# A change to a kernel

A Trainium2 kernel in Tile. Each change is traced through the code before it is run; then its result is given, and at the end why.

## The inputs

From the reference program:

~~~python
D_MODEL = 1024
BATCH = 1
SEQ = 1024
DEPTH = 1
D_MIX = D_MODEL
D_RWKV = D_MIX // 2
D_CONV = D_MIX - D_RWKV
HEAD_DIM = 64
N_RWKV_HEADS = D_RWKV // HEAD_DIM
N_CONV_GROUPS = D_CONV // HEAD_DIM
W_LORA = 32
A_LORA = 32
V_LORA = 32
G_LORA = 96
CONV_WIDTH = 31
FFN_CONV_WIDTH = 3
D_FF = 2816
GLU_COLS = 2 * D_CONV
RWKV_COLS = 3 * D_RWKV + W_LORA + A_LORA + G_LORA
COLS_FIRST = GLU_COLS + RWKV_COLS
COLS_REST = COLS_FIRST + V_LORA
RMS_EPS = 1e-6
LN_EPS = 1e-5
GN_EPS = 64e-5
kernel_name = "rwkv7_conformer_hymba_convffn_trunk"
_drawn_inputs = setup_inputs
def setup_inputs(seed: int = 0) -> dict:
    key = jax.random.key(seed)
    ks = iter(jax.random.split(key, 40))
    f32 = jnp.float32
    def nrm(shape, scale):
        return jax.random.normal(next(ks), shape, f32) * scale
    def unif(shape, lo, hi):
        return jax.random.uniform(next(ks), shape, f32, lo, hi)
    L, Lr = DEPTH, DEPTH - 1
    return {
        "x": nrm((BATCH, SEQ, D_MODEL), 1.0),
        "w_in_first": nrm((D_MODEL, COLS_FIRST), D_MODEL ** -0.5),
        "mu_first": unif((RWKV_COLS,), 0.0, 1.0),
        "w_in_rest": nrm((Lr, D_MODEL, COLS_REST), D_MODEL ** -0.5),
        "mu_rest": unif((Lr, RWKV_COLS + V_LORA), 0.0, 1.0),
        "vres_v0": nrm((Lr, D_RWKV), 0.5),
        "vres_up": nrm((Lr, V_LORA, D_RWKV), 0.1),
        "decay_w0": unif((L, D_RWKV), -6.0, 1.0),
        "decay_up": nrm((L, W_LORA, D_RWKV), 0.1),
        "iclr_a0": nrm((L, D_RWKV), 0.5),
        "iclr_up": nrm((L, A_LORA, D_RWKV), 0.1),
        "gate_up": nrm((L, G_LORA, D_RWKV), G_LORA ** -0.5),
        "k_k": 0.85 + nrm((L, D_RWKV), 0.05),
        "k_a": 1.0 + nrm((L, D_RWKV), 0.05),
        "r_k": nrm((L, N_RWKV_HEADS, HEAD_DIM), 0.1),
        "lnx_g": 1.0 + nrm((L, D_RWKV), 0.05),
        "lnx_b": nrm((L, D_RWKV), 0.01),
        "cconv_w": nrm((L, CONV_WIDTH, D_CONV), CONV_WIDTH ** -0.5),
        "cconv_b": nrm((L, D_CONV), 0.01),
        "cln_g": 1.0 + nrm((L, D_CONV), 0.05),
        "cln_b": nrm((L, D_CONV), 0.01),
        "w_out": nrm((L, D_MIX, D_MODEL), D_MIX ** -0.5),
        "norm_pre_mix": 1.0 + nrm((L, D_MODEL), 0.05),
        "norm_post_mix": 1.0 + nrm((L, D_MODEL), 0.05),
        "norm_pre_ffn": 1.0 + nrm((L, D_MODEL), 0.05),
        "norm_post_ffn": 1.0 + nrm((L, D_MODEL), 0.05),
        "ffn_up": nrm((L, D_MODEL, 2 * D_FF), D_MODEL ** -0.5),
        "ffn_conv_w": nrm((L, FFN_CONV_WIDTH, 2 * D_FF), FFN_CONV_WIDTH ** -0.5),
        "ffn_conv_b": nrm((L, 2 * D_FF), 0.01),
        "ffn_down": nrm((L, D_FF, D_MODEL), D_FF ** -0.5),
    }
def setup_inputs(seed=0):
    import zlib
    import numpy as np
    out = dict(_drawn_inputs(seed))
    spreads = {}
    factors = {'decay_up': 3.732, 'lnx_b': 8.0, 'cconv_b': 4.803, 'cln_b': 8.0, 'ffn_conv_b': 7.022}
    for name, (base, spread) in spreads.items():
        noise = np.random.default_rng([zlib.crc32(name.encode()), seed]).standard_normal(out[name].shape)
        drawn = base * np.exp(spread * noise) if base else spread * noise
        out[name] = __import__('jax').numpy.asarray(drawn.astype(out[name].dtype))
    for name, factor in factors.items():
        out[name] = (out[name] * factor).astype(out[name].dtype)
    return out
~~~

## The kernel

This version passes the check below.

~~~python
import math
from contextlib import ExitStack, contextmanager
from types import SimpleNamespace
import numpy as np
import concourse.bacc as bacc
import concourse.bass as bass
import concourse.mybir as mybir
import concourse.tile as tile
from concourse.bass_utils import run_bass_kernel_spmd
F32 = mybir.dt.float32
F32R = mybir.dt.float32r
BF16 = mybir.dt.bfloat16
AF = mybir.ActivationFunctionType
ALU = mybir.AluOpType
AX = mybir.AxisListType
PSUM = bass.MemoryType.PSUM
DRAM = bass.MemoryType.DRAM
P = 128
SEQ = 1024
D = 1024
KT = D // P
HALF = 512
QUARTER = 256
CH = 64
NCH = QUARTER // CH
NH = 8
D_RWKV = 512
D_CONV = 512
W_LORA = 32
A_LORA = 32
G_LORA = 96
CONV_W = 31
D_FF = 2816
FT = D_FF // P
GLU = 2 * D_CONV
RMS_EPS = 1e-6
LN_EPS = 1e-5
GN_EPS = 64e-5
DECAY = math.exp(-0.5)
POOL_LO = 4
WB = (2, 2, 2)
BUFS = {"rk": 4, "v": 2, "gd": 1, "pt": 6, "l8": 5, "cb": 6, "r": 3,
        "bvg": 2, "mixr": 1, "co": 6, "c": 4, "cacc": 1, "t2": 2, "ct": 1}
PRIO = {"rwkv": 1000, "norm": 200000, "conv": 300000, "proj": 400000}
PARAMS = [
    ("mu_r", 4), ("mu_k", 4), ("mu_v", 4), ("mu_wa", 1), ("mu_g", 1),
    ("k_k", 4), ("k_a", 4), ("r_k", 4), ("lnx_g", 4), ("lnx_b", 4),
    ("w0", 4), ("a0", 4), ("cb", 4), ("cln_g", 4), ("cln_b", 4),
    ("pre_mix", 8), ("pre_ffn", 8), ("cw", 4 * CONV_W),
    ("fw", 3 * 2 * FT), ("fb", 2 * FT),
]
POFF = {}
_o = 0
for _n, _c in PARAMS:
    POFF[_n] = _o
    _o += _c
NPAR = _o
CONSTS = [("ident", 128), ("blk", 128), ("mask", 65), ("scan", 256)]
COFF = {}
_o = 0
for _n, _c in CONSTS:
    COFF[_n] = (_o, _o + _c)
    _o += _c
NCONST = _o
def constants():
    c = np.zeros((P, NCONST), np.float32)
    def put(name, v):
        c[:, COFF[name][0]:COFF[name][1]] = v
    i = np.arange(P)
    put("ident", np.eye(P))
    put("blk", (i[:, None] // 64) == (i[None, :] // 64))
    put("mask", (i[:, None] % CH) <= np.arange(-1, CH)[None, :])
    put("scan", (np.arange(QUARTER) % CH != 0)[None, :])
    return c
class Trunk:
    def __init__(self, ctx, tc, a):
        self.ctx, self.tc, self.nc, self.a = ctx, tc, tc.nc, a
        self.at = dict(PRIO)
        self.n = self.nw = 0
        self.pool_lo = 0
    def nm(self, s):
        self.n += 1
        return f"{s}_{self.n}"
    @contextmanager
    def stream(self, name):
        old, self.tc.cur_priority = self.tc.cur_priority, self.at[name]
        yield
        self.at[name], self.tc.cur_priority = self.tc.cur_priority, old
    def bank(self, tag="pb"):
        return self.psum.tile([P, 512], F32, tag=tag, bufs=self.banks[tag], name=self.nm(tag))
    def tl(self, tag, shape, dt=F32):
        return self.mix.tile(shape, dt, tag=tag, bufs=BUFS[tag], name=self.nm(tag))
    def par(self, name, j, n=P):
        c = POFF[name] + j
        return self.params[:n, c:c + 1]
    def con(self, name):
        return self.const[:, COFF[name][0]:COFF[name][1]]
    def mm(self, out, lhsT, rhs, start=True, stop=True, skip=False):
        return self.nc.tensor.matmul(out, lhsT, rhs, start=start, stop=stop, skip_group_check=skip)
    def after(self, i, first):
        self.tc.add_manual_dep(
            i.ins, first.ins.name,
            mybir.DependencyInfo(mybir.DependencyClass.NoSync, mybir.DependencyReason.DATA),
            reason="the bank's first matmul clears it")
    def transpose(self, out, in_, n=P):
        self.nc.tensor.transpose(out, in_, self.con("ident")[:n, :n])
    def rstd(self, out, ssum, scale, eps, tag="var"):
        n = out.shape[1]
        v = self.small.tile([P, 8], F32, tag=tag, name=self.nm("var"))
        self.nc.vector.tensor_scalar(v[:, :n], ssum, scale, eps, ALU.mult, ALU.add)
        self.nc.gpsimd.tensor_tensor(out, v[:, :n], self.mhalf[:, :n], ALU.pow)
    def split(self, hi, lo, src, pool=False):
        self.nc.scalar.copy(hi, src)
        eng = self.nc.gpsimd if pool else self.nc.vector
        eng.tensor_tensor(lo, src, hi.bitcast(F32), ALU.subtract)
    def weight(self, src, shape):
        with self.tc.high_priority():
            raw = self.wp.tile(shape, F32, tag="wr", bufs=WB[0], name=self.nm("wr"))
            self.nc.sync.dma_start(raw, src)
            hi = self.wp.tile(shape, F32R, tag="wh", bufs=WB[1], name=self.nm("wh"))
            lo = self.wp.tile(shape, F32R, tag="wl", bufs=WB[2], name=self.nm("wl"))
            self.nw += 1
            self.split(hi, lo, raw, self.nw % 4 < self.pool_lo)
        return hi, lo
    def setup(self):
        nc, tc, ctx, a = self.nc, self.tc, self.ctx, self.a
        pool = lambda name, **kw: ctx.enter_context(tc.tile_pool(name=name, bufs=1, **kw))
        self.cp = pool("const")
        self.small = ctx.enter_context(tc.tile_pool(name="small", bufs=4))
        self.wp = ctx.enter_context(tc.tile_pool(name="wp", bufs=1))
        self.hp = ctx.enter_context(tc.tile_pool(name="hp", bufs=2 * KT))
        self.dp = pool("dram", space=DRAM)
        cp = self.cp
        self.params = cp.tile([P, NPAR], F32, name="params")
        nc.sync.dma_start(self.params, a["params"])
        self.const = cp.tile([P, NCONST], F32, name="const")
        nc.sync.dma_start(self.const, a["consts"])
        self.mhalf = cp.tile([P, 8], F32, name="mhalf")
        nc.gpsimd.memset(self.mhalf, -0.5)
        self.mixd = self.dp.tile([SEQ, D], F32, name="mixd")
        self.x1d = self.dp.tile([SEQ, D], F32, name="x1d")
        self.ssq = cp.tile([P, 8, 4], F32, name="ssq")
    def setup_mixer(self, ctx):
        nc, tc, a = self.nc, self.tc, self.a
        pool = lambda name, bufs=1: ctx.enter_context(tc.tile_pool(name=name, bufs=bufs))
        cp = pool("mconst")
        self.mix = pool("mix")
        self.psum = ctx.enter_context(tc.tile_pool(name="psum", bufs=1, space=PSUM))
        self.banks = {"pb": 2, "pn": 1, "pe": 2}
        self.xs = [self.psum.tile([P, 512], F32, name=f"xs{g}") for g in range(2)]
        self.dw = cp.tile([P, 1024], F32, name="dw")
        self.Y = self.psum.tile([P, 512], F32, name="Y")
        self.lora = cp.tile([P, 2, D_RWKV], F32, name="lora")
        nc.sync.dma_start(self.lora, a["lora"])
        n = POFF["k_k"]
        self.omu = cp.tile([P, n], F32, name="omu")
        nc.vector.tensor_scalar(self.omu, self.params[:, :n], -1.0, 1.0, ALU.mult, ALU.add)
        ka = POFF["k_a"]
        self.hw0 = cp.tile([P, 8], F32, name="hw0")
        nc.vector.tensor_scalar(self.hw0, self.params[:, POFF["w0"]:POFF["w0"] + 8], 0.5, None, ALU.mult)
        self.ka = cp.tile([P, 8], F32, name="ka")
        ka = self.params[:, POFF["k_a"]:POFF["k_a"] + 4]
        nc.vector.tensor_scalar(self.ka[:, 0:4], ka, 0.5, None, ALU.mult)
        nc.vector.tensor_scalar(self.ka[:, 4:8], ka, -0.5, 1.0, ALU.mult, ALU.add)
        cw = self.params[:, POFF["cw"]:POFF["cw"] + 4 * CONV_W]
        nc.vector.tensor_scalar(cw, cw, 0.5, None, ALU.mult)
        self.carry = cp.tile([P, n], F32, name="carry")
        self.ccarry = cp.tile([P, 4, CONV_W - 1], F32, name="ccarry")
    def channels(self, rows, gname, hs, toks):
        nc = self.nc
        n = len(rows) * P
        per = 512 // n
        for k0 in range(0, KT, per):
            ps = self.bank("pn")
            for i in range(per):
                k = k0 + i
                for t, row in enumerate(rows):
                    o = (k % 4) * P
                    self.transpose(ps[:, i * n + t * P:i * n + (t + 1) * P], row[k // 4][:, o:o + P])
            for i in range(per):
                g = self.par(gname, k0 + i)
                hi, lo = hs[k0 + i]
                pv = ps[:, i * n:(i + 1) * n]
                nc.scalar.activation(hi[:, toks], pv, AF.Copy, scale=g)
                nc.vector.scalar_tensor_tensor(lo[:, toks], pv, g, hi[:, toks].bitcast(F32), ALU.mult, ALU.subtract)
    def pairs(self, what):
        return [tuple(self.hp.tile([P, HALF], F32R, tag="h", name=self.nm(what)) for _ in range(2))
                for _ in range(KT)]
    def norm_rows(self, h, rows):
        nc = self.nc
        for t, row in enumerate(rows):
            rs = slice(h * HALF + t * P, h * HALF + (t + 1) * P)
            ss = self.small.tile([P, 4], F32, tag="ss", name=self.nm("ss"))
            for j in range(2):
                nc.sync.dma_start(row[j], self.a["x"][rs, j * 512:(j + 1) * 512])
                junk = self.tl("pt", [P, 512])
                nc.scalar.activation(junk, row[j], AF.Square, accum_out=ss[:, j:j + 1])
            nc.vector.tensor_tensor(ss[:, 2:3], ss[:, 0:1], ss[:, 1:2], ALU.add)
            self.rstd(ss[:, 3:4], ss[:, 2:3], 1.0 / D, RMS_EPS)
            for j in range(2):
                nc.scalar.activation(row[j], row[j], AF.Copy, scale=ss[:, 3:4])
    def project(self, src, m, hs):
        ps = self.bank()
        for j in range(2):
            wh, wl = self.weight(src[j], [P, 4, m])
            for kk in range(4):
                hi, lo = hs[4 * j + kk]
                first, last = j == 0 and kk == 0, j == 1 and kk == 3
                self.mm(ps[:m], wh[:, kk], hi, start=first, stop=False)
                self.mm(ps[:m], wh[:, kk], lo, start=False, stop=False)
                self.mm(ps[:m], wl[:, kk], hi, start=False, stop=last)
        return ps
    def shift(self, ps, out, mu, h, n=P):
        nc = self.nc
        m = self.params[:n, mu:mu + 1]
        with self.tc.high_priority():
            nc.scalar.activation(out, ps[:n], AF.Copy, scale=self.omu[:n, mu:mu + 1])
            if h == 1:
                nc.vector.scalar_tensor_tensor(
                    out[:, 0:1], self.carry[:n, mu:mu + 1], m, out[:, 0:1], ALU.mult, ALU.add)
            else:
                nc.vector.tensor_copy(self.carry[:n, mu:mu + 1], ps[:n, HALF - 1:HALF])
            nc.vector.scalar_tensor_tensor(
                out[:, 1:], ps[:n, :HALF - 1], m, out[:, 1:], ALU.mult, ALU.add)
    def wa_in(self, h, hs, st):
        nc = self.nc
        ps = self.project(self.a["w_wa"], 64, hs)
        wa = self.dw[0:64, 0:HALF]
        self.shift(ps, wa, POFF["mu_wa"], h, 64)
        nc.scalar.activation(wa[:W_LORA], wa[:W_LORA], AF.Tanh)
        st["wa"] = wa
    def gate_in(self, h, hs, st):
        nc = self.nc
        ps = self.project(self.a["w_g"], G_LORA, hs)
        g = self.tl("gd", [G_LORA, HALF])
        self.shift(ps, g, POFF["mu_g"], h, G_LORA)
        nc.scalar.activation(g, g, AF.Tanh, scale=0.5)
        nc.vector.tensor_scalar(g, g, 0.5, 0.5, ALU.mult, ALU.add)
        st["g"] = g
    def rkv_in(self, h, hs, st, name):
        name, pp = name
        j = "rkv".index(name)
        t = self.tl("v" if name == "v" else "rk", [P, 2, HALF])
        for l in range(2):
            i = 4 * j + 2 * pp + l
            self.shift(self.project(self.a["w_in"][i], P, hs), t[:, l], POFF["mu_r"] + i, h)
        st[name, pp] = t
    def glu_in(self, h, hs, st, i):
        nc, a = self.nc, self.a
        ps2 = self.project(a["w_in"][16 + i], P, hs)
        c = self.tl("c", [P, CONV_W - 1 + HALF])
        with self.tc.high_priority():
            nc.scalar.activation(c[:, CONV_W - 1:], ps2, AF.Tanh, scale=0.5)
        ps1 = self.project(a["w_in"][12 + i], P, hs)
        if h == 0:
            nc.gpsimd.memset(c[:, :CONV_W - 1], 0.0)
        else:
            nc.gpsimd.tensor_copy(c[:, :CONV_W - 1], self.ccarry[:, i])
        with self.tc.high_priority():
            nc.vector.scalar_tensor_tensor(c[:, CONV_W - 1:], c[:, CONV_W - 1:], 1.0, ps1, ALU.add, ALU.mult)
        if h == 0:
            nc.gpsimd.tensor_copy(self.ccarry[:, i], c[:, HALF:])
        st["c", i] = c
    def conv(self, st, i, pool=False):
        nc = self.nc
        c, co = st["c", i], self.tl("co", [P, HALF])
        st["co", i] = co
        w = lambda j: self.par("cw", i * CONV_W + j)
        nc.scalar.activation(co, c[:, :HALF], AF.Identity, scale=w(0), bias=self.par("cb", i))
        for j in range(1, CONV_W):
            if pool:
                t = self.tl("ct", [P, HALF])
                nc.scalar.activation(t, c[:, j:j + HALF], AF.Copy, scale=w(j))
                nc.gpsimd.tensor_tensor(co, co, t, ALU.add)
                continue
            nc.vector.scalar_tensor_tensor(co, c[:, j:j + HALF], w(j), co, ALU.mult, ALU.add)
    def conv_norm(self, st):
        nc = self.nc
        co = [st["co", i] for i in range(4)]
        for t in range(4):
            sl = slice(t * P, (t + 1) * P)
            ps = self.bank("pn")
            for i in range(4):
                self.transpose(ps[:, i * P:(i + 1) * P], co[i][:, sl])
            bs = self.small.tile([P, 6], F32, tag="cs", name=self.nm("bs"))
            nc.vector.bn_stats(bs, ps)
            mv = self.small.tile([P, 4], F32, tag="cs", name=self.nm("mv"))
            nc.vector.bn_aggr(mv[:, 0:2], bs)
            self.rstd(mv[:, 2:3], mv[:, 1:2], 1.0, LN_EPS, "cv")
            xn = self.tl("t2", [P, D_CONV])
            nc.vector.tensor_scalar(xn, ps, mv[:, 0:1], mv[:, 2:3], ALU.subtract, ALU.mult)
            ps = self.bank("pn")
            for i in range(4):
                self.transpose(ps[:, i * P:(i + 1) * P], xn[:, i * P:(i + 1) * P])
            for i in range(4):
                nc.scalar.activation(co[i][:, sl], ps[:, i * P:(i + 1) * P], AF.Silu,
                                     bias=self.par("cln_b", i), scale=self.par("cln_g", i))
    def elementwise(self, q, st):
        nc = self.nc
        off = (q % 2) * QUARTER
        tok = slice(off, off + QUARTER)
        w3 = lambda t: t.rearrange("p l (c t) -> p l c t", c=NCH)
        flat = lambda t: t.rearrange("p l t -> p (l t)")
        temp = lambda: self.tl("pt", [P, 2, QUARTER])
        halves = [slice(l * QUARTER, (l + 1) * QUARTER) for l in range(2)]
        w = SimpleNamespace(off=off, st=st, GD=[], bon=[], R=[], CB=[], bv=[])
        w.GE = self.small.tile([P, NCH, NH], F32, tag="GE", bufs=2, name=self.nm("GE"))
        w.AR, w.BK = (self.tl("l8", [P, 4, NCH, 2, CH]) for _ in range(2))
        kks = []
        for pp in range(2):
            k, kk = st["k", pp][:, :, tok], temp()
            ss = self.bank("pe")
            for l in range(2):
                nc.scalar.activation(kk[:, l], k[:, l], AF.Square, scale=self.par("k_k", 2 * pp + l))
            self.mm(ss, self.con("blk"), flat(kk))
            nc.vector.tensor_scalar(flat(kk), ss, 1e-24, None, ALU.max)
            kks.append(kk)
        for kk in kks:
            nc.scalar.activation(kk, kk, AF.Ln)
        for kk in kks:
            nc.scalar.activation(kk, kk, AF.Exp, scale=-0.5)
        for pp in range(2):
            r, k = (st[n, pp][:, :, tok] for n in "rk")
            ar, bk = w.AR[:, 2 * pp:2 * pp + 2], w.BK[:, 2 * pp:2 * pp + 2]
            kk, sg, aa, e = kks[pp], temp(), temp(), temp()
            wf, av = self.bank("pe"), self.bank("pe")
            for l in range(2):
                p = 2 * pp + l
                cs = slice(p * P, (p + 1) * P)
                so = halves[l]
                self.mm(wf[:, so], self.lora[:W_LORA, 0, cs], st["wa"][:W_LORA, tok])
                self.mm(av[:, so], self.lora[W_LORA:64, 0, cs], st["wa"][W_LORA:, tok])
                nc.scalar.activation(sg[:, l], wf[:, so], AF.Tanh, bias=self.hw0[:, p:p + 1], scale=0.5)
                nc.scalar.activation(aa[:, l], av[:, so], AF.Tanh, bias=self.hw0[:, 4 + p:5 + p], scale=0.5)
            nc.vector.tensor_scalar(flat(sg), flat(sg), 1.0, None, ALU.add)
            for l in range(2):
                nc.vector.tensor_tensor_scan(sg[:, l], self.con("scan"), sg[:, l], 0.0, ALU.mult, ALU.add)
                nc.vector.scalar_tensor_tensor(kk[:, l], k[:, l], self.par("k_k", 2 * pp + l), kk[:, l],
                                               ALU.mult, ALU.mult)
            nc.scalar.activation(e, sg, AF.Exp, scale=-0.5 * DECAY)
            nc.scalar.activation(sg, sg, AF.Exp, scale=0.5 * DECAY)
            nc.vector.tensor_tensor(ar[:, :, :, 0, 1:], w3(kk)[:, :, :, 1:], w3(e)[:, :, :, :CH - 1], ALU.mult)
            nc.gpsimd.tensor_copy(ar[:, :, :, 0, 0:1], w3(kk)[:, :, :, 0:1])
            nc.vector.tensor_tensor(ar[:, :, :, 1, :], w3(r), w3(e), ALU.mult)
            gd = self.small.tile([P, 2 * NCH], F32, tag="gd", bufs=4, name=self.nm("gd"))
            last = w3(e)[:, :, :, CH - 1]
            nc.scalar.copy(gd.rearrange("p (l c) -> p l c", l=2), last)
            for hd in range(2):
                nc.scalar.copy(w.GE[64:128, :, 4 * pp + hd:4 * pp + hd + 3:2],
                               last[64 * hd:64 * hd + 64].rearrange("p l c -> p c l"))
            nc.vector.scalar_tensor_tensor(flat(kk), flat(aa), 1.0, flat(kk), ALU.add, ALU.mult)
            nc.vector.scalar_tensor_tensor(bk[:, :, :, 1, :], w3(kk), -0.5, w3(sg), ALU.mult, ALU.mult)
            for l in range(2):
                p = 2 * pp + l
                nc.scalar.activation(aa[:, l], aa[:, l], AF.Identity,
                                     bias=self.ka[:, 4 + p:5 + p], scale=self.ka[:, p:p + 1])
            nc.vector.tensor_tensor(aa, aa, k, ALU.mult)
            nc.vector.tensor_tensor(bk[:, :, :, 0, :], w3(aa), w3(sg), ALU.mult)
            for l in range(2):
                nc.vector.scalar_tensor_tensor(aa[:, l], r[:, l], self.par("r_k", 2 * pp + l), aa[:, l],
                                               ALU.mult, ALU.mult)
            w.GD.append(gd)
            w.bon.append(aa)
        return w
    def scores(self, w, j):
        nc = self.nc
        AR, BK = w.AR, w.BK
        if j == 0:
            w.L = self.tl("l8", [P, NCH * NH, CH])
        Lq = w.L
        mask = lambda o: self.con("mask")[:, o:o + CH].unsqueeze(1).broadcast_to([P, 4, CH])
        for c in (2 * j, 2 * j + 1):
            CB = self.tl("cb", [P, NH, 2, CH])
            w.CB.append(CB)
            for hd in range(2):
                hp = slice(64 * hd, 64 * hd + 64)
                ps = self.bank("pe")
                for p in range(4):
                    self.mm(ps[:, p * P:(p + 1) * P], BK[hp, p, c].rearrange("p a t -> p (a t)"),
                            AR[hp, p, c].rearrange("p a t -> p (a t)"))
                pv = ps.rearrange("p (u a t) -> p u a t", u=4, a=2)
                us = slice(c * NH + hd, (c + 1) * NH, 2)
                nc.vector.tensor_tensor(Lq[:, us], pv[:, :, 0], mask(0), ALU.mult)
                nc.vector.tensor_tensor(CB[:, hd::2, 0], pv[:, :, 1], mask(1), ALU.mult)
    def keys(self, w):
        nc = self.nc
        for pp in range(2):
            bv = w.BK[:, 2 * pp:2 * pp + 2].rearrange("p l c a t -> p (l c) (a t)")
            ge = w.GD[pp].unsqueeze(2).broadcast_to([P, 2 * NCH, 2 * CH])
            nc.vector.tensor_tensor(bv, bv, ge, ALU.mult)
        for c in range(NCH):
            ps = self.bank("pe")
            for p in range(4):
                self.transpose(ps[:, p * P:(p + 1) * P], w.BK[:, p, c].rearrange("p a t -> p (a t)"))
            nc.scalar.copy(w.CB[c][:, :, 1], ps.rearrange("p (h t) -> p h t", h=NH))
        w.RT = RT = self.tl("l8", [P, NCH * NH, CH])
        nc.gpsimd.memset(RT[32:64, :, 0:32], 0.0)
        rv = RT.rearrange("p (c q d) t -> p d q c t", c=NCH, q=4)
        for hd in range(2):
            for l in range(2):
                ls = slice(2 * l, 2 * l + 2)
                nc.scalar.copy(rv[64:128, hd, ls], w.AR[64 * hd:64 * hd + 64, ls, :, 1])
    def bonus(self, w):
        nc = self.nc
        st, off = w.st, w.off
        for j in range(2):
            bo = self.bank("pe")
            b = self.tl("bvg", [P, 4, P])
            for pp in range(2):
                self.mm(bo[:, pp * 256:(pp + 1) * 256], self.con("blk"), w.bon[pp][:, :, j * P:(j + 1) * P])
            for pp in range(2):
                nc.vector.tensor_tensor(b[:, 2 * pp:2 * pp + 2],
                                        bo[:, pp * 256:(pp + 1) * 256].rearrange("p (l t) -> p l t", l=2),
                                        st["v", pp][:, :, off + j * P:off + (j + 1) * P], ALU.mult)
            w.bv.append(b)
    def inverses(self, w):
        nc = self.nc
        Lq = w.L
        Dq = self.dw.rearrange("p (i j) -> p i j", i=32)
        for b in range(2):
            s = slice(64 + 32 * b, 96 + 32 * b)
            nc.vector.transpose(Dq[s], Lq[s, :, 32 * b:32 * b + 32].rearrange("p u t -> p t u"))
        dv = Dq[64:128]
        nc.gpsimd.memset(dv.rearrange("p i j -> p (i j)")[:, ::33], 1.0)
        for j in range(1, 31):
            n = 31 - j
            tmp = self.small.tile([P, 256], F32, tag="sub", bufs=1, name=self.nm("sub"))
            tv = tmp[64:128, :n * j].rearrange("p (i c) -> p i c", i=n)
            nc.vector.tensor_tensor(tv, dv[:, j + 1:, j:j + 1].broadcast_to([64, n, j]),
                                    dv[:, j:j + 1, :j].broadcast_to([64, n, j]), ALU.mult)
            w.mark = nc.vector.tensor_tensor(dv[:, j + 1:, :j], dv[:, j + 1:, :j], tv, ALU.add)
    def merge(self, w):
        nc = self.nc
        Lq, Dq = w.L, self.dw.rearrange("p (i j) -> p i j", i=32)
        RT, tm = w.RT, Dq[32:64, 16:32]
        for b in range(2):
            s = slice(64 + 32 * b, 96 + 32 * b)
            o = slice(32 * b, 32 * b + 32)
            nc.vector.transpose(RT[o, :, o].rearrange("p u i -> p i u"), Dq[s])
        nc.vector.transpose(Lq[64:96, :, 0:32].rearrange("p u j -> p j u"), Dq[64:96].rearrange("p i j -> p j i"))
        lv = Lq.rearrange("p (c q d) t -> p d q c t", c=NCH, q=4)
        for hf in range(2):
            ps = self.bank("pe")
            for u in range(16):
                g = 16 * hf + u
                self.mm(ps[32:64, u * 32:(u + 1) * 32], Lq[64:96, g, 32:64], Lq[64:96, g, 0:32])
            nc.scalar.copy(tm, ps[32:64].rearrange("p (u t) -> p u t", u=16))
            ps = self.bank("pe")
            for u in range(16):
                g = 16 * hf + u
                self.mm(ps[0:32, u * 32:(u + 1) * 32], tm[:, u], RT[32:64, g, 32:64])
            nc.scalar.copy(RT[0:32, 16 * hf:16 * hf + 16, 32:64], ps[0:32].rearrange("p (u t) -> p u t", u=16))
            cs = slice(2 * hf, 2 * hf + 2)
            for hd in range(2):
                nc.scalar.copy(lv[64:128, hd, :, cs], w.AR[64 * hd:64 * hd + 64, :, cs, 0])
    def values(self, w, c):
        R = w.R[c]
        for g in range(2):
            ps = self.xs[g][0:64, 256:512]
            for l in range(2):
                self.transpose(ps[:, l * P:(l + 1) * P],
                               w.st["v", g][:, l, w.off + c * CH:w.off + (c + 1) * CH])
            self.nc.scalar.copy(R[0:64, 4 * g:4 * g + 4], ps.rearrange("p (h t) -> p h t", h=4))
    def recurrence(self, w, c, mixr, last):
        nc = self.nc
        Lq, RT, R, CB, Y = w.L, w.RT, w.R[c], w.CB[c], self.Y
        yr = slice(64 * (c % 2), 64 * (c % 2) + 64)
        heads = lambda t: t.rearrange("p (h t) -> p h t", t=CH)
        if not last:
            nxt = self.tl("r", [P, NH, CH])
            if c == NCH - 1:
                self.R = nxt
            else:
                w.R.append(nxt)
        first = None
        for g in range(2):
            hs = range(4 * g, 4 * g + 4)
            gs = slice(4 * g, 4 * g + 4)
            xs = self.xs[g]
            o = lambda h, b=0: slice(b + (h % 4) * CH, b + (h % 4 + 1) * CH)
            for h in hs:
                self.mm(xs[0:64, o(h)], Lq[:, c * NH + h], R[:, h])
            for h in hs:
                i = self.mm(Y[yr, h * CH:(h + 1) * CH], RT[64:128, c * NH + h], R[64:128, h],
                            start=first is None, stop=False, skip=True)
                if first is None:
                    first = i
                else:
                    self.after(i, first)
            XG = self.small.tile([P, 4, CH], F32, tag="XG", bufs=2, name=self.nm("XG"))
            nc.scalar.copy(XG[0:64], heads(xs[0:64, 0:256]))
            if not last:
                nc.gpsimd.tensor_tensor(XG[64:128], R[64:128, gs],
                                        w.GE[64:128, c, gs].unsqueeze(2).broadcast_to([64, 4, CH]), ALU.mult)
            for h in hs:
                self.mm(xs[64:128, o(h)], RT[0:64, c * NH + h], XG[0:64, h % 4])
            nc.scalar.copy(R[64:128, gs], heads(xs[64:128, 0:256]))
            if not last:
                for h in hs:
                    self.mm(xs[64:128, o(h, 256)], CB[:, h, 1], R[:, h])
                nc.vector.tensor_tensor(nxt[64:128, gs], heads(xs[64:128, 256:512]), XG[64:128], ALU.add)
            for h in hs:
                self.mm(Y[yr, h * CH:(h + 1) * CH], CB[:, h, 0], R[:, h], start=False, stop=True, skip=True)
        if c % 2:
            o = w.off + (c - 1) * CH
            nc.scalar.copy(mixr[:, :, o:o + P], Y.rearrange("p (a t) -> p a t", a=4))
    def finish(self, w, j, mixr):
        nc = self.nc
        ts = slice(w.off + j * P, w.off + (j + 1) * P)
        ms = mixr[:, :, ts]
        y = ms.rearrange("p a (b t) -> p a b t", b=2)
        y2 = self.bank("pe").rearrange("p (a b t) -> p a b t", a=4, b=2)
        s = self.small.tile([P, 3, 4, 2], F32, tag="gn", name=self.nm("gn"), bufs=3)
        bc = lambda t: t.unsqueeze(3).broadcast_to([P, 4, 2, CH])
        f8 = lambda t: t.rearrange("p a b -> p (a b)")
        nc.vector.tensor_reduce(s[:, 0], y, AX.X, ALU.add)
        nc.vector.tensor_scalar(s[:, 0], s[:, 0], -1.0 / CH, None, ALU.mult)
        nc.vector.tensor_tensor(y, y, bc(s[:, 0]), ALU.add)
        nc.scalar.activation(y2, y, AF.Square)
        nc.vector.tensor_reduce(s[:, 1], y2, AX.X, ALU.add)
        self.rstd(f8(s[:, 2]), f8(s[:, 1]), 1.0 / CH, GN_EPS, "gv")
        nc.vector.tensor_tensor(y, y, bc(s[:, 2]), ALU.mult)
        ps, gp = self.bank("pe"), self.bank("pe")
        for p in range(4):
            o = slice(p * P, (p + 1) * P)
            self.transpose(ps[:, o], ms[:, p])
        for p in range(4):
            o = slice(p * P, (p + 1) * P)
            self.mm(gp[:, o], self.lora[:G_LORA, 1, o], w.st["g"][:, ts])
        for p in range(4):
            nc.scalar.activation(ms[:, p], ps[:, p * P:(p + 1) * P], AF.Identity,
                                 bias=self.par("lnx_b", p), scale=self.par("lnx_g", p))
        nc.vector.tensor_tensor(ms, ms, w.bv[j], ALU.add)
        nc.vector.tensor_tensor(ms, ms, gp.rearrange("p (a t) -> p a t", a=4), ALU.mult)
    def rows_project(self, acts, src, nk, tags, evac):
        for ch in range(2):
            pss = [self.bank(t) for t in tags]
            for k in range(nk):
                wh, wl = self.weight(src[ch, k], [P, 512])
                hi, lo = acts[k]
                for t in range(4):
                    s = slice(t * P, (t + 1) * P)
                    self.mm(pss[t], hi[:, s], wh, start=k == 0, stop=False)
                    self.mm(pss[t], hi[:, s], wl, start=False, stop=False)
                    self.mm(pss[t], lo[:, s], wh, start=False, stop=k == nk - 1)
            for t in range(4):
                evac(t, ch, pss[t])
    def w_out(self, h, mixr, co):
        nc = self.nc
        if h == 0:
            acts = self.pairs("m")
        else:
            acts = []
            for tags in (("l8", "l8"), ("l8", "l8")):
                two = [self.tl(n, [P, 4, HALF], F32R) for n in tags]
                acts += [tuple(b[:, k] for b in two) for k in range(4)]
        for k in range(KT):
            self.split(*acts[k], mixr[:, k] if k < 4 else co[k - 4])
        def evac(ch, pss):
            for b, ps in enumerate(pss):
                o = self.tl("t2", [P, 512])
                with self.tc.high_priority():
                    nc.vector.tensor_copy(o, ps)
                    for t in range(2):
                        tt = 4 * h + 2 * b + t
                        c = slice(t * 256, (t + 1) * 256)
                        nc.scalar.activation(ps[:, c], ps[:, c], AF.Square, accum_out=self.ssq[:, tt, ch:ch + 1])
                r = h * HALF + b * 256
                nc.sync.dma_start(
                    self.mixd[r:r + 256, ch * 256:(ch + 1) * 256].rearrange("(t p) c -> p t c", t=2),
                    o.rearrange("p (t c) -> p t c", t=2))
        for ch in range(4):
            pss = [self.bank(), self.bank()]
            first = [None, None]
            for k2 in range(KT // 2):
                wh, wl = self.weight(self.a["w_out"][ch, k2], [P, 2, 256])
                for kk in range(2):
                    k = 2 * k2 + kk
                    hi, lo = acts[k]
                    for t in range(4):
                        s = slice(t * P, (t + 1) * P)
                        out = pss[t // 2][:, (t % 2) * 256:(t % 2 + 1) * 256]
                        start = k == 0 and t % 2 == 0
                        i = self.mm(out, hi[:, s], wh[:, kk], start=start, stop=False, skip=True)
                        if start:
                            first = i
                        elif k == 0:
                            self.after(i, first)
                        self.mm(out, hi[:, s], wl[:, kk], start=False, stop=False, skip=True)
                        self.mm(out, lo[:, s], wh[:, kk], start=False, stop=k == KT - 1, skip=True)
            evac(ch, pss)
    def setup_ffn(self, ctx):
        nc, tc = self.nc, self.tc
        pool = lambda name, bufs=1: ctx.enter_context(tc.tile_pool(name=name, bufs=bufs))
        cp = pool("fconst")
        self.psum = ctx.enter_context(tc.tile_pool(name="psum2", bufs=1, space=PSUM))
        self.banks = {"pb": 6, "pn": 2}
        self.rowp = pool("rowp")
        self.ap = pool("actp", 2 * FT)
        self.hbp = pool("hbp", 4)
        self.f2p = pool("f2p", 5)
        self.post_mix, self.post_ffn = (cp.tile([P, D], F32, name=n) for n in ("post_mix", "post_ffn"))
        nc.sync.dma_start(self.post_mix, self.a["post_mix"].broadcast_to([P, D]))
        nc.sync.dma_start(self.post_ffn, self.a["post_ffn"].broadcast_to([P, D]))
        self.fcarry = cp.tile([P, 2 * FT, 2], F32, name="fcarry")
        self.fss = cp.tile([P, 8, 2], F32, name="fss")
    def row(self, tag, n):
        return self.rowp.tile([P, D], F32, tag=tag, bufs=n, name=self.nm(tag))
    def norm_ffn(self, h, row, post):
        nc = self.nc
        hs = self.pairs("f")
        for tp in range(2):
            rows = []
            for t in range(2):
                tt = 4 * h + 2 * tp + t
                rs = slice(tt * P, (tt + 1) * P)
                m, x = row(), row()
                nc.sync.dma_start(m, self.mixd[rs])
                nc.sync.dma_start(x, self.a["x"][rs])
                s = self.small.tile([P, 4], F32, tag="ss", name=self.nm("ss"))
                nc.vector.tensor_reduce(s[:, 0:1], self.ssq[:, tt], AX.X, ALU.add)
                self.rstd(s[:, 1:2], s[:, 0:1], 1.0 / D, RMS_EPS)
                nc.vector.scalar_tensor_tensor(m, m, s[:, 1:2], post, ALU.mult, ALU.mult)
                nc.vector.tensor_tensor(x, x, m, ALU.add)
                nc.sync.dma_start(self.x1d[rs], x)
                nc.scalar.activation(m, x, AF.Square, accum_out=s[:, 2:3])
                self.rstd(s[:, 3:4], s[:, 2:3], 1.0 / D, RMS_EPS)
                nc.scalar.activation(m, x, AF.Copy, scale=s[:, 3:4])
                rows.append((m[:, :512], m[:, 512:]))
            self.channels(rows, "pre_ffn", hs, slice(tp * 256, (tp + 1) * 256))
        return hs
    def ffn_up(self, h, hs):
        nc, a = self.nc, self.a
        acts = []
        for i in range(FT):
            accs = []
            for br in range(2):
                ch = br * FT + i
                ps = self.project(a["ffn_up"][ch], P, hs)
                hb = self.hbp.tile([P, 2 + HALF], F32, tag="hb", name=self.nm("hb"))
                with self.tc.high_priority():
                    nc.scalar.copy(hb[:, 2:], ps)
                if h == 0:
                    nc.gpsimd.memset(hb[:, :2], 0.0)
                    nc.gpsimd.tensor_copy(self.fcarry[:, ch], hb[:, HALF:])
                else:
                    nc.gpsimd.tensor_copy(hb[:, :2], self.fcarry[:, ch])
                acc = self.f2p.tile([P, HALF], F32, tag="f2", name=self.nm("acc"))
                w = lambda j: self.par("fw", j * 2 * FT + ch)
                if br == 0:
                    nc.vector.tensor_scalar(acc, hb[:, :HALF], w(0), self.par("fb", ch), ALU.mult, ALU.add)
                    for j in (1, 2):
                        nc.vector.scalar_tensor_tensor(acc, hb[:, j:j + HALF], w(j), acc, ALU.mult, ALU.add)
                else:
                    tmp = self.f2p.tile([P, HALF], F32, tag="f2", name=self.nm("tmp"))
                    nc.gpsimd.tensor_scalar(acc, hb[:, :HALF], w(0), self.par("fb", ch), ALU.mult, ALU.add)
                    for j in (1, 2):
                        nc.gpsimd.tensor_scalar(tmp, hb[:, j:j + HALF], w(j), None, ALU.mult)
                        nc.gpsimd.tensor_tensor(acc, acc, tmp, ALU.add)
                accs.append(acc)
            nc.scalar.activation(accs[0], accs[0], AF.Gelu_apprx_tanh)
            nc.vector.tensor_tensor(accs[0], accs[0], accs[1], ALU.mult)
            hi = self.ap.tile([P, HALF], F32R, tag="act", name=self.nm("ahi"))
            lo = self.ap.tile([P, HALF], F32R, tag="act", name=self.nm("alo"))
            self.split(hi, lo, accs[0])
            acts.append((hi, lo))
        return acts
    def ffn_down(self, h, acts):
        nc = self.nc
        rows = [None] * 4
        def evac(t, ch, ps):
            tt = 4 * h + t
            rs = slice(tt * P, (tt + 1) * P)
            if ch == 0:
                rows[t] = self.row("row", 5)
            f = rows[t]
            cs = slice(ch * 512, (ch + 1) * 512)
            with self.tc.high_priority():
                nc.vector.tensor_copy(f[:, cs], ps)
                nc.scalar.activation(ps, ps, AF.Square, accum_out=self.fss[:, tt, ch:ch + 1])
            if ch == 0:
                return
            s = self.small.tile([P, 2], F32, tag="ss", name=self.nm("ss"))
            nc.vector.tensor_tensor(s[:, 0:1], self.fss[:, tt, 0:1], self.fss[:, tt, 1:2], ALU.add)
            self.rstd(s[:, 1:2], s[:, 0:1], 1.0 / D, RMS_EPS)
            x = self.row("row", 5)
            nc.sync.dma_start(x, self.x1d[rs])
            nc.vector.scalar_tensor_tensor(f, f, s[:, 1:2], self.post_ffn, ALU.mult, ALU.mult)
            nc.vector.tensor_tensor(x, x, f, ALU.add)
            nc.sync.dma_start(self.a["out"][rs], x)
        self.rows_project(acts, self.a["ffn_down"], FT, ("pb",) * 4, evac)
    def run(self):
        self.setup()
        sts = [{}, {}]
        with ExitStack() as ctx:
            self.setup_mixer(ctx)
            self.pool_lo = POOL_LO
            h0 = self.mixer(sts)
            self.pool_lo = 0
        with ExitStack() as ctx:
            self.setup_ffn(ctx)
            acts = self.ffn_up(0, h0)
            h1 = self.norm_ffn(1, lambda: self.row("nrow", 4), self.post_mix)
            self.ffn_down(0, acts)
            acts = self.ffn_up(1, h1)
            self.ffn_down(1, acts)
    def mixer(self, sts):
        nc = self.nc
        W = [None] * 4
        mixes = [None] * 2
        def project(h, hs, names):
            with self.stream("proj"):
                for n in names.split():
                    if n == "w":
                        self.wa_in(h, hs, sts[h])
                    elif n == "g":
                        self.gate_in(h, hs, sts[h])
                    elif n[0] == "u":
                        self.glu_in(h, hs, sts[h], int(n[1]))
                    else:
                        self.rkv_in(h, hs, sts[h], (n[0], int(n[1])))
        def elementwise(q):
            with self.stream("rwkv"):
                W[q] = self.elementwise(q, sts[q // 2])
        def chunk(q, c):
            with self.stream("rwkv"):
                if c == 0:
                    W[q].R.append(self.R)
                self.values(W[q], c)
                self.recurrence(W[q], c, mixes[q // 2], q == 3 and c == NCH - 1)
        def step(fn, q, *args):
            if q < 4:
                with self.stream("rwkv"):
                    fn(W[q], *args)
        def prepare(q):
            c = lambda i: chunk(q - 1, i) if q else None
            f = lambda i: step(self.finish, q - 1, i, mixes[(q - 1) // 2]) if q else None
            c(0)
            step(self.scores, q, 0)
            c(1)
            c(2)
            f(0)
            step(self.scores, q, 1)
            c(3)
            if q != 2:
                step(self.bonus, q)
            step(self.inverses, q)
            step(self.keys, q)
            f(1)
        def conv(h, tiles, q=None):
            if q is None:
                with self.stream("conv"):
                    for i in tiles:
                        self.conv(sts[h], i, True)
                return
            with self.stream("conv"), self.tc.issue_after(W[q].mark.ins):
                for i in tiles:
                    self.conv(sts[h], i)
        def conv_norm(h):
            with self.stream("conv"):
                self.conv_norm(sts[h])
        def channels(rows, hs):
            with self.stream("norm"):
                self.channels(rows, "pre_mix", hs, slice(0, HALF))
        cut = lambda t: (t[:, :512], t[:, 512:])
        with self.stream("norm"):
            two = [self.tl("l8", [P, 2, D]) for _ in range(2)]
            rows = [cut(two[t // 2][:, t % 2]) for t in range(4)]
            self.norm_rows(0, rows)
        hs = self.pairs("h")
        channels(rows, hs)
        self.R = self.tl("r", [P, NH, CH])
        nc.vector.memset(self.R[64:128], 0.0)
        project(0, hs, "k0 k1 w r0 r1")
        with self.stream("norm"):
            two = self.tl("mixr", [P, 2, D])
            rows = [cut(two[:, t]) for t in range(2)]
            rows += [cut(self.tl("cb", [P, D])), tuple(self.tl("co", [P, 512]) for _ in range(2))]
            self.norm_rows(1, rows)
        elementwise(0)
        project(0, hs, "v0 v1 g")
        prepare(0)
        elementwise(1)
        step(self.merge, 0)
        project(0, hs, "u0 u1")
        conv(0, (0, 1), 0)
        project(0, hs, "u2 u3")
        hs = self.pairs("h")
        channels(rows, hs)
        mixes[0] = self.tl("mixr", [P, 4, HALF])
        prepare(1)
        project(1, hs, "k0 k1 w r0 r1")
        elementwise(2)
        step(self.merge, 1)
        conv(0, (2, 3), 1)
        conv_norm(0)
        project(1, hs, "u0 u1 u2 u3")
        prepare(2)
        project(1, hs, "v0 v1 g")
        step(self.bonus, 2)
        elementwise(3)
        step(self.merge, 2)
        conv(1, (2, 3))
        conv(1, (0, 1), 2)
        with self.stream("proj"):
            self.w_out(0, mixes[0], [sts[0]["co", i] for i in range(4)])
        mixes[1] = self.tl("mixr", [P, 4, HALF])
        prepare(3)
        step(self.merge, 3)
        conv_norm(1)
        with self.stream("norm"):
            post = self.tl("rk", [P, D])
            nc.sync.dma_start(post, self.a["post_mix"].broadcast_to([P, D]))
            h0 = self.norm_ffn(0, lambda: self.tl("rk", [P, D]), post)
        prepare(4)
        with self.stream("proj"):
            self.w_out(1, mixes[1], [sts[1]["co", i] for i in range(4)])
        return h0
def pack(ins):
    f = lambda n: np.asarray(ins[n], np.float32)
    out = {}
    out["x"] = f("x").reshape(SEQ, D)
    w = f("w_in_first")
    def kmajor(cols):
        m = cols.shape[1]
        return np.ascontiguousarray(cols.reshape(2, 4, P, m).transpose(0, 2, 1, 3))
    q0 = GLU
    starts = [q0 + i * P for i in range(12)] + [i * P for i in range(8)]
    out["w_in"] = np.stack([kmajor(w[:, s:s + P]) for s in starts])
    o3 = q0 + 3 * D_RWKV
    out["w_wa"] = kmajor(w[:, o3:o3 + W_LORA + A_LORA])
    out["w_g"] = kmajor(w[:, o3 + W_LORA + A_LORA:])
    lora = np.zeros((P, 2, D_RWKV), np.float32)
    lora[:W_LORA, 0] = f("decay_up")[0]
    lora[W_LORA:W_LORA + A_LORA, 0] = f("iclr_up")[0]
    lora[:G_LORA, 1] = f("gate_up")[0]
    out["lora"] = lora
    def rows(m, nk):
        return np.ascontiguousarray(m.reshape(nk, P, 2, 512).transpose(2, 0, 1, 3))
    out["w_out"] = np.ascontiguousarray(
        f("w_out")[0].reshape(KT // 2, 2, P, 4, 256).transpose(3, 0, 2, 1, 4))
    out["ffn_down"] = rows(f("ffn_down")[0], FT)
    up = f("ffn_up")[0]
    out["ffn_up"] = np.ascontiguousarray(up.reshape(2, 4, P, 2 * FT, P).transpose(3, 0, 2, 1, 4))
    mu = f("mu_first")
    def pad(v):
        r = np.zeros(P, np.float32)
        r[:v.size] = v
        return r
    o = 3 * D_RWKV
    vals = {
        "mu_r": mu[:512], "mu_k": mu[512:1024], "mu_v": mu[1024:1536],
        "mu_wa": pad(mu[o:o + 64]), "mu_g": pad(mu[o + 64:]),
        "k_k": f("k_k")[0], "k_a": f("k_a")[0], "r_k": f("r_k")[0].reshape(-1),
        "lnx_g": f("lnx_g")[0], "lnx_b": f("lnx_b")[0], "w0": f("decay_w0")[0], "a0": f("iclr_a0")[0],
        "cb": f("cconv_b")[0], "cln_g": f("cln_g")[0], "cln_b": f("cln_b")[0],
        "pre_mix": f("norm_pre_mix")[0], "pre_ffn": f("norm_pre_ffn")[0],
        "cw": f("cconv_w")[0].reshape(CONV_W, 4, P).transpose(1, 0, 2).reshape(-1),
        "fw": f("ffn_conv_w")[0].reshape(-1), "fb": f("ffn_conv_b")[0],
    }
    out["params"] = np.ascontiguousarray(
        np.concatenate([vals[n].reshape(c, P) for n, c in PARAMS]).T)
    out["consts"] = constants()
    out["post_mix"] = f("norm_post_mix")
    out["post_ffn"] = f("norm_post_ffn")
    return out
def build(nc, arrays):
    a = {n: nc.dram_tensor(n, v.shape, F32, kind="ExternalInput").ap() for n, v in arrays.items()}
    a["out"] = nc.dram_tensor("out", (SEQ, D), F32, kind="ExternalOutput").ap()
    with tile.TileContext(nc, schedule_with_timeline_sim=True) as tc, ExitStack() as ctx:
        Trunk(ctx, tc, a).run()
def kernel(**inputs):
    arrays = pack(inputs)
    nc = bacc.Bacc("TRN2", target_bir_lowering=False, num_devices=1)
    build(nc, arrays)
    res = run_bass_kernel_spmd(nc, [arrays], core_ids=[0])
    return np.asarray(res.results[0]["out"]).reshape(np.shape(inputs["x"]))
~~~

## The check

Each version is built for the chip and then run in the instruction-level simulator with its race detector on. The run must end, and the outputs must be finite and agree with the reference within bounds. A version can fail by a data race, a semaphore race, a deadlock, NaN or inf, wrong values, a read of memory that it has not written, or a refusal by the build. The simulator fills memory that was never written with NaN and refuses most reads of bytes that still belong to an earlier tile. Tile gives a tile its slot at its first write; tiles of one tag take their slots in the order in which the code first writes them, while other ready work may be reordered; a deadlock over slots is found when the kernel is built.

## Change 1, to the kernel above

~~~diff
--- before.py
+++ after.py
@@ -39,8 +39,8 @@
 DECAY = math.exp(-0.5)
 POOL_LO = 4
 WB = (2, 2, 2)
-BUFS = {"rk": 4, "v": 2, "gd": 1, "pt": 6, "l8": 5, "cb": 6, "r": 3,
-        "bvg": 2, "mixr": 1, "co": 6, "c": 4, "cacc": 1, "t2": 2, "ct": 1}
+BUFS = {"rk": 4, "v": 2, "gd": 1, "pt": 6, "l8": 5, "ca": 8, "ck": 5, "r": 3,
+        "bvg": 2, "mixr": 1, "co": 5, "c": 4, "cacc": 1, "t2": 2, "ct": 1}
 PRIO = {"rwkv": 1000, "norm": 200000, "conv": 300000, "proj": 400000}
 PARAMS = [
     ("mu_r", 4), ("mu_k", 4), ("mu_v", 4), ("mu_wa", 1), ("mu_g", 1),
@@ -303,7 +303,7 @@
         flat = lambda t: t.rearrange("p l t -> p (l t)")
         temp = lambda: self.tl("pt", [P, 2, QUARTER])
         halves = [slice(l * QUARTER, (l + 1) * QUARTER) for l in range(2)]
-        w = SimpleNamespace(off=off, st=st, GD=[], bon=[], R=[], CB=[], bv=[])
+        w = SimpleNamespace(off=off, st=st, GD=[], bon=[], R=[], CA=[], CK=[], bv=[])
         w.GE = self.small.tile([P, NCH, NH], F32, tag="GE", bufs=2, name=self.nm("GE"))
         w.AR, w.BK = (self.tl("l8", [P, 4, NCH, 2, CH]) for _ in range(2))
         kks = []
@@ -370,8 +370,8 @@
         Lq = w.L
         mask = lambda o: self.con("mask")[:, o:o + CH].unsqueeze(1).broadcast_to([P, 4, CH])
         for c in (2 * j, 2 * j + 1):
-            CB = self.tl("cb", [P, NH, 2, CH])
-            w.CB.append(CB)
+            CA = self.tl("ca", [P, NH, CH])
+            w.CA.append(CA)
             for hd in range(2):
                 hp = slice(64 * hd, 64 * hd + 64)
                 ps = self.bank("pe")
@@ -381,7 +381,7 @@
                 pv = ps.rearrange("p (u a t) -> p u a t", u=4, a=2)
                 us = slice(c * NH + hd, (c + 1) * NH, 2)
                 nc.vector.tensor_tensor(Lq[:, us], pv[:, :, 0], mask(0), ALU.mult)
-                nc.vector.tensor_tensor(CB[:, hd::2, 0], pv[:, :, 1], mask(1), ALU.mult)
+                nc.vector.tensor_tensor(CA[:, hd::2], pv[:, :, 1], mask(1), ALU.mult)
     def keys(self, w):
         nc = self.nc
         for pp in range(2):
@@ -392,7 +392,9 @@
             ps = self.bank("pe")
             for p in range(4):
                 self.transpose(ps[:, p * P:(p + 1) * P], w.BK[:, p, c].rearrange("p a t -> p (a t)"))
-            nc.scalar.copy(w.CB[c][:, :, 1], ps.rearrange("p (h t) -> p h t", h=NH))
+            CK = self.tl("ck", [P, NH, CH])
+            w.CK.append(CK)
+            nc.scalar.copy(CK, ps.rearrange("p (h t) -> p h t", h=NH))
         w.RT = RT = self.tl("l8", [P, NCH * NH, CH])
         nc.gpsimd.memset(RT[32:64, :, 0:32], 0.0)
         rv = RT.rearrange("p (c q d) t -> p d q c t", c=NCH, q=4)
@@ -463,7 +465,7 @@
             self.nc.scalar.copy(R[0:64, 4 * g:4 * g + 4], ps.rearrange("p (h t) -> p h t", h=4))
     def recurrence(self, w, c, mixr, last):
         nc = self.nc
-        Lq, RT, R, CB, Y = w.L, w.RT, w.R[c], w.CB[c], self.Y
+        Lq, RT, R, CA, CK, Y = w.L, w.RT, w.R[c], w.CA[c], w.CK[c], self.Y
         yr = slice(64 * (c % 2), 64 * (c % 2) + 64)
         heads = lambda t: t.rearrange("p (h t) -> p h t", t=CH)
         if not last:
@@ -497,10 +499,10 @@
             nc.scalar.copy(R[64:128, gs], heads(xs[64:128, 0:256]))
             if not last:
                 for h in hs:
-                    self.mm(xs[64:128, o(h, 256)], CB[:, h, 1], R[:, h])
+                    self.mm(xs[64:128, o(h, 256)], CK[:, h], R[:, h])
                 nc.vector.tensor_tensor(nxt[64:128, gs], heads(xs[64:128, 256:512]), XG[64:128], ALU.add)
             for h in hs:
-                self.mm(Y[yr, h * CH:(h + 1) * CH], CB[:, h, 0], R[:, h], start=False, stop=True, skip=True)
+                self.mm(Y[yr, h * CH:(h + 1) * CH], CA[:, h], R[:, h], start=False, stop=True, skip=True)
         if c % 2:
             o = w.off + (c - 1) * CH
             nc.scalar.copy(mixr[:, :, o:o + P], Y.rearrange("p (a t) -> p a t", a=4))
@@ -737,16 +739,16 @@
             f = lambda i: step(self.finish, q - 1, i, mixes[(q - 1) // 2]) if q else None
             c(0)
             step(self.scores, q, 0)
+            step(self.scores, q, 1)
             c(1)
+            step(self.inverses, q)
             c(2)
             f(0)
-            step(self.scores, q, 1)
             c(3)
+            step(self.keys, q)
+            f(1)
             if q != 2:
                 step(self.bonus, q)
-            step(self.inverses, q)
-            step(self.keys, q)
-            f(1)
         def conv(h, tiles, q=None):
             if q is None:
                 with self.stream("conv"):
@@ -775,7 +777,7 @@
         with self.stream("norm"):
             two = self.tl("mixr", [P, 2, D])
             rows = [cut(two[:, t]) for t in range(2)]
-            rows += [cut(self.tl("cb", [P, D])), tuple(self.tl("co", [P, 512]) for _ in range(2))]
+            rows += [tuple(self.tl(n, [P, 512]) for _ in range(2)) for n in ("ck", "co")]
             self.norm_rows(1, rows)
         elementwise(0)
         project(0, hs, "v0 v1 g")
~~~

### Trace

**Step 1: the diff, hunk by hunk.**
- `BUFS`: tag `cb` (6 slots) is removed, `ca` (8) and `ck` (5) are added, and `co` goes from 6 to 5.
- `elementwise`: the namespace holds `CA`, `CK` in place of `CB`.
- `scores`: allocates `CA` `[P, NH, CH]` per chunk and writes `CA[:, hd::2]`.
- `keys`: allocates `CK` after each chunk's transposes and copies into it.
- `recurrence`: reads `CA[c]`, `CK[c]` in place of the two halves of `CB[c]`.
- `prepare`: both `scores` before c(1), `inverses` before c(2), `keys` after c(3), `bonus` last.
- `mixer`: the third row of `norm_rows(1)` sits in two `ck` tiles instead of one `cb`.

**Step 2: space.** Before, `cb` took 6·4096 = 24576 bytes per partition and `co` 6·2048 = 12288, in all 36864. After, `ca` takes 8·2048 = 16384, `ck` 5·2048 = 10240 and `co` 5·2048 = 10240, in all 36864. The pool does not grow by a byte.

**Step 3: names and contents.** Is `w.CB` still read anywhere? `scores`, `keys` and `recurrence` held its uses, and all three are renamed. `CA[:, hd::2]` is [128,4,64], matching `pv[:, :, 1]` and `mask(1)`. In `keys`, pair p's transpose puts channel 64·hd+d in column p·128+64·hd+d, so the `(h t)` view gives h = 2p+hd, which is what `CK[:, h]` reads. VectorE and ScalarE each read one PSUM bank and write fp32 SBUF. The matmul operands `CA[:, h]` and `CK[:, h]` are [128,64] and lie in SBUF. These forms are legal.

**Step 4: the row tuple.** `[tuple(self.tl(n, [P, 512]) for _ in range(2)) for n in ("ck", "co")]` gives two 2-tuples. `norm_rows` uses `row[j]` and `channels` uses `row[k // 4][:, o:o + P]`, with o at most 384. Each half is written by its DMA before the Square and the scaling. The bytes are all covered.

**Step 5: `ck` slots, first trips.** ck1 and ck2 are the rows. `keys(0)` makes ck3, ck4, ck5 and ck6. The first three find free slots, and ck6 must wait for one of the five to be freed, such as ck1 or ck2. Their last reader is `channels(rows, hs)` for half 1, which stands later in the code. Is there a cycle? That `channels` call writes `pairs("h")`, 16 tiles in 16 slots, so it needs all `project(0, ...)` calls finished. Those need `pb`, the weights, `rk`, `v`, `gd` and four `c` slots, all first uses. None reads `CK` or uses `pe`. `channels` itself uses `pn`. So it can run while ck6 waits.

**Step 6: what ck6 holds meanwhile.** Its `ps` from `pe` is already written, so one of two `pe` banks is held. `elementwise(1)` is left with the other bank and may be slowed until then; so may `bonus(0)` and `merge(0)`. Does `project(0, "u0 u1")` need any of them? `glu_in` touches `c`, `ccarry`, `pb`, the weights and `hs`, so none of them. `conv(0, (0, 1), 0)` is tied to `W[0].mark`, set in `inverses(0)`, which precedes `keys(0)` and needs L0; besides, `channels` does not read its result. The hold ends at the latest once `channels` has read ck1. The cost is time, not a cycle.

**Step 7: `ck`, later trips.** `keys(1)` needs four slots. Chunks 0 to 3 of quarter 0 have by then been read, since `keys` follows `c(3)`. The same count holds for q=2 and q=3. The last tile, q=3 chunk 3, is written and not read because `last` skips it; nothing later needs its slot.

**Step 8: `ca` slots.** q=0 takes 1 to 4 and q=1 takes 5 to 8, before c(1) of q=0 is done. For q=2, ca9 needs ca1, last read in c(0) of quarter 0, well in the past. Eight slots carry two quarters.

**Step 9: `co` with 5 slots.** co1 and co2 are rows. co3 and co4 are conv(0,(0,1)). co5 takes the fifth slot. co6 waits for a row tile, read by `channels`, which precedes conv(0,(2,3)). co7 takes the other row slot. co8, the second tile of `conv(1, (2, 3))`, needs a half-0 tile, released only by the splits of `w_out(0)`, later in the code. Do those splits need conv(1)? They need `mixes[0]` (complete with f(1) in `prepare(2)`), the half-0 `co` tiles after `conv_norm(0)`, and `pairs("m")`, freed when `project(1, ...)` ends. That last needs half-0 `c` tiles freed by conv(0), and `v` and `gd` freed in `prepare(2)`. No conv(1) product is among them. `ct` may be held by the waiting convolution, but only `conv` uses it. With 6 slots co9 already waited on these same splits, so the step is one tile earlier. co9 and co10 wait for the k=5 and k=6 splits; four tiles are released for three waits.

**Step 10: `l8` against the new order.** At `prepare(1)`: AR1, BK1, L0, RT0 and L1 fill five, L1 having waited for AR0 in `merge(0)`. RT1 in `keys(1)` needs L0 or RT0 freed, which `c(3)` does, ahead of it. AR2 and BK2 then take one freed slot and BK1's, freed after `keys(1)`. Quarter 3 repeats this, and `w_out(1)` takes four after `prepare(4)`.

**Step 11: `inverses` early.** It reads all of `Lq`, and both `scores` now precede it. It overwrites `dw[64:128]`, last read by `merge(q-1)`, which stands before `prepare(q)`. `wa` and `tm` use partitions 0 to 63. `w.RT` is first needed in `merge(q)`, after `keys(q)`. `keys` scales `BK` in place after both `scores` have read it.

**Step 12: `bonus` late.** `bvg` has two slots; both earlier tiles are read by f(0) and f(1), now before it, which loosens the old wait. `bon` keeps two `pt` slots until then; `finish` and `keys` allocate no `pt`, and `elementwise(q+1)` follows. `bonus(1)` reads half-0 `v`, replaced only after `prepare(2)`. For q=2 `bonus` still runs after half-1 `v` exists.

**Step 13: PSUM groups.** Could the moves disturb `Y` or `xs`? `scores`, `keys` and `bonus` write whole `pe` tiles of their own; `inverses` uses no PSUM. The `first`/`after` edges in `recurrence` are unchanged, so no other group's start clears Y's bits, which the Trainium skill's PSUM page describes as cleared per bank and quadrant.

**Step 14: weighing.** The riskiest new access is the fourth `CK` of `keys(0)`, waiting for a slot while holding a `pe` bank; `channels(rows, hs)`, which depends on `norm_rows(1)`, `project(0, ...)` and `pn`, closes it. Next is co8, closed by the `self.split(...)` loop of `w_out(0)`. Values, space and operand rules hold. The forecast is a pass, with a slot deadlock as the residual risk.

Verdict before the run: it passes the check (chance of passing: 85 in 100).

### Result

The version passed the check.

## Why change 1 passed

A near version deadlocked:

~~~text
DeadlockException: Deadlock detected!
Tile bvg_375_1947 (needed by I-1950, InstTensorTensor from kernel.py::414) is waiting for a slot of tag 'bvg' of pool 'mix' (bufs=2); all of that tag's slots are held by bvg_203_1009, bvg_205_1015.
Tile pe_411_2108 (needed by I-2113, InstActivation from kernel.py::521) is waiting for a slot of tag 'pe' of pool 'psum' (bufs=2); all of that tag's slots are held by pe_374_1946, pe_376_1952.
Tile rk_999_5582 (needed by I-5583, InstDMACopy from kernel.py::815) is waiting for a slot of tag 'rk' of pool 'mix' (bufs=4); all of that tag's slots are held by rk_433_2256, rk_448_2337, rk_470_2459, rk_485_2540.
[cut]
~~~

From that version to this one:

~~~diff
--- before.py
+++ after.py
@@ -742,6 +742,4 @@
             step(self.scores, q, 1)
             c(1)
-            if q != 2:
-                step(self.bonus, q)
             step(self.inverses, q)
             c(2)
@@ -750,4 +748,6 @@
             step(self.keys, q)
             f(1)
+            if q != 2:
+                step(self.bonus, q)
         def conv(h, tiles, q=None):
             if q is None:
~~~

The tightest place is `bonus(1)`. It writes `bo = self.bank("pe")`, then multiplies it by `v` into `b = self.tl("bvg", [P, 4, P])`, once per j. `pe` and `bvg` have two slots each, and quarter 0's two `bvg` tiles are freed only by `nc.vector.tensor_tensor(ms, ms, w.bv[j], ALU.add)` in `finish`.

This version puts `step(self.bonus, q)` after `f(1)`, so both readers come first and no `bo` waits on a reader that still needs a `pe` bank.

The near version ran it after `c(1)`, before `f(0)`. Its message shows bvg_375_1947 waiting on bvg_203_1009 and bvg_205_1015, while pe_374_1946 and pe_376_1952 hold both banks. The numbers 374, 375, 376 fit `bo`, `b`, `bo`. The activation wanting pe_411_2108, at line 521 as counted from the first diff's hunk headers, is `nc.scalar.activation(y2, y, AF.Square)` in `f(0)`, which must run before the add that frees a slot. The `rk` line is likely downstream.

The older kernel ran `bonus` between `f(0)` and `f(1)`: the first `b` had a slot, only one `bo` could wait, and `finish` can go through one bank at a time. The rule is in the message and the printed slot counts.

On a chip. No chip run of this version is shown, and a pass in the simulator leaves that open.

The trace in hindsight. The forecast was right. Step 12 decided it: both `bvg` tiles are read by `f(0)` and `f(1)` before `bonus`. It never followed the two `bo` banks that an earlier `bonus` would hold, and step 14 ranked `CK` and `co` above it. Step 11 is false in "It reads all of `Lq`": `inverses` reads partitions 64 to 127 and, on each half, only one 32-column diagonal block, though for all 32 units, so its need for both `scores` stands. Step 10 is too strict in "RT1 in `keys(1)` needs L0 or RT0 freed": the transposes that last read BK1 stand before RT1's first write in `keys`, so BK1's slot could serve as well. The other counts hold: 36864 bytes on both sides, `ck6` waiting for a slot, `co8` the first to wait on the `w_out` splits. The pass settles the doubts over `ck`, `co` and `l8` slots for this build.

To carry over. When a step that fills a PSUM bank and then evacuates it into a tile of a two-slot tag is moved, check whether the reader that frees the tag's old tiles comes before it, or needs the same banks after it.
